# A change to a kernel

A Trainium2 kernel in raw Bass. Each change is traced through the code before it is run; then its result is given, and at the end why.

## The inputs

From the reference program:

~~~python
D_MODEL = 1024
BATCH = 1
SEQ = 512
DEPTH = 2
RW_HEADS = 8
RW_HEAD_DIM = 64
RW_WIDTH = RW_HEADS * RW_HEAD_DIM
RW_DECAY_RANK = 64
RW_ICLR_RANK = 64
RW_GATE_RANK = 128
RW_COLS = 3 * RW_WIDTH + RW_DECAY_RANK + RW_ICLR_RANK + RW_GATE_RANK
RW_GN_EPS = 64e-5
RET_HEADS = 4
RET_QK_DIM = 64
RET_V_DIM = 128
RET_QK_WIDTH = RET_HEADS * RET_QK_DIM
RET_V_WIDTH = RET_HEADS * RET_V_DIM
RET_COLS = 2 * RET_QK_WIDTH + 2 * RET_V_WIDTH
RET_CHUNK = 128
ROPE_BASE = 10000.0
SG_GROUPS = 4
SG_CHUNK = 128
SG_WIDTH = 512
SG_GROUP_DIM = SG_WIDTH // SG_GROUPS
SG_COLS = 2 * SG_WIDTH
N_BRANCH = 3
BRANCH_WIDTH = 512
GATE_COLS = N_BRANCH * D_MODEL
IN_COLS = RW_COLS + RET_COLS + SG_COLS + GATE_COLS
D_FF = 2816
CONV_WIDTH = 3
EPS = 1e-6
DEPTH_2 = 1
MEM_LEN = 256
HEAD_DIM = 64
CONV_CH = D_MODEL // 4
ATTN_HEADS = (3 * D_MODEL // 4) // HEAD_DIM
ATTN_WIDTH = ATTN_HEADS * HEAD_DIM
MIX_WIDTH = CONV_CH + ATTN_WIDTH
IN_WIDTH = 2 * CONV_CH + 3 * ATTN_WIDTH
MEM_HEADS = 4
def setup_inputs(seed=0):
    out = dict(first_inputs(seed))
    for name, value in second_inputs(seed + 1).items():
        if name != "x":
            out[name + "_2"] = value
    return out
def setup_inputs(seed=0):
    import zlib
    import numpy as np
    out = dict(_drawn_inputs(seed))
    spreads = {}
    factors = {'rw_w_up': 8.0,
     'rw_a0': 2.961,
     'rw_k_k': 3.79,
     'rw_k_a': 2.928,
     'rw_lnx_g': 2.936,
     'sg_ln_g': 3.261,
     'sg_ln_b': 5.347,
     'conv_ln_g_2': 3.464,
     'conv_ln_b_2': 4.935,
     'conv_out_g_2': 4.209,
     'xattn_norm_g_2': 8.0,
     'mem_norm_g_2': 8.0,
     'b_group_2': 26.408,
     'b_router_2': 58.08,
     'final_norm_g_2': 7.918,
     'moe_norm_g_2': 8.0}
    for name, (base, spread) in spreads.items():
        noise = np.random.default_rng([zlib.crc32(name.encode()), seed]).standard_normal(out[name].shape)
        drawn = base * np.exp(spread * noise) if base else spread * noise
        out[name] = __import__('jax').numpy.asarray(drawn.astype(out[name].dtype))
    for name, factor in factors.items():
        out[name] = (out[name] * factor).astype(out[name].dtype)
    return out
~~~

## The kernel

This version passes the check below. Parts that the changes do not touch are left out, as marked.

~~~python
from contextlib import ExitStack
import numpy as np
import concourse.bass as bass
from concourse import mybir
F32 = mybir.dt.float32
F32R = mybir.dt.float32r
ALU = mybir.AluOpType
ACT = mybir.ActivationFunctionType
AX = mybir.AxisListType
P = 128
D = 1024
S = 512
KD = D // P
# ... lines 14 to 23 left out
DECAY = float(np.exp(-0.5))
# ... lines 25 to 32 left out
MEM_LEN = 256
# ... lines 34 to 38 left out
TWO_PI = (6.28125, 0.0019353032, 2 * np.pi - 6.28125 - 0.0019353032)
# ... lines 40 to 100 left out
    act.activation(out, sums, ACT.Ln, bias=eps, scale=scale).then_inc(sem, 1)
# ... lines 102 to 142 left out
def front_phase(nc, T, f, stale, weights, layer, R, homes, y_ret, y_sg, back, W, rec, Q):
# ... lines 144 to 146 left out
    B = FrontWork(nc, T, homes)
# ... lines 148 to 152 left out
    with ExitStack() as ctx:
# ... lines 154 to 213 left out
        def _(pool):
# ... lines 215 to 232 left out
            pool.sem_inc(f["w_lo"], 2)
# ... lines 234 to 525 left out
        def _(dve):
            link = Chain(dve, f["clock"])
            def rotate(t):
# ... lines 529 to 532 left out
                dve.sem_inc(f["rotated"], 1)
# ... lines 534 to 547 left out
            def shift(t, n, d):
# ... lines 549 to 577 left out
            def bias_group(group):
# ... lines 579 to 584 left out
                dve.sem_inc(f["biased"], 1)
# ... lines 586 to 606 left out
            def betas(j):
# ... lines 608 to 614 left out
                if j == PAIRS - 1:
                    dve.sem_inc(rec["operands_ready"], 1)
# ... lines 617 to 629 left out
            def scale_tables():
                dve.wait_ge(f["ret_loaded"], 32)
                for e in range(2):
                    nc.vector.tensor_tensor(B.cossin[:, e, :], B.cossin[:, e, :], B.r[:, :], ALU.mult).then_inc(
                        f["tables_scaled"], 1)
                dve.wait_ge(f["tables_scaled"], 2)
# ... lines 636 to 648 left out
            scale_tables()
# ... lines 650 to 658 left out
            for h in range(RET_HEADS):
                decays(h)
                if h == 3:
                    shift(12, 12, B.sg_tmp[:, 0, :])
                    shift(13, 13, B.sg_tmp[:, 1, :])
# ... lines 664 to 885 left out
        n, part = chunk_part(slot)
# ... lines 887 to 912 left out
        n, part = chunk_part(slot)
# ... lines 914 to 926 left out
        if g is not None and t in TURNS:
# ... lines 928 to 946 left out
    link = Chain(dve, q["clock"])
# ... lines 948 to 959 left out
        n, part = chunk_part(slot)
# ... lines 961 to 1066 left out
def back_phase(nc, T, f, q, stale, layer, R, y_ret, y_sg, B, Q, late, gain):
# ... lines 1068 to 1094 left out
    with nc.Block() as block:
# ... lines 1096 to 1154 left out
        def _(pe):
            beneath = recurrence_tensor(nc, T, pe, q, Q)
            def passes(n, bank, hi, lo, cols, start, stop):
                for k, (x_hi, x_lo) in enumerate(zip(hi, lo)):
                    nc.tensor.matmul(bank, B.w_hi[:, n % 2, k, :], x_hi[:, cols], start=start and k == 0, stop=False)
                for k, (x_hi, x_lo) in enumerate(zip(hi, lo)):
                    nc.tensor.matmul(bank, B.w_hi[:, n % 2, k, :], x_lo[:, cols], start=False, stop=False)
                pe.wait_ge(f["w_lo"], n + 1)
                for k, (x_hi, x_lo) in enumerate(zip(hi, lo)):
# ... lines 1164 to 1232 left out
            def sum_squares(x, first):
                nc.tensor.matmul(T.ps[6][:, :], T.ones[:, :], x, start=first, stop=not first).then_inc(f["x_summed"], 1)
# ... lines 1235 to 1286 left out
            def sum_next(m):
# ... lines 1288 to 1293 left out
                nc.tensor.matmul(T.ps[6][:, :], T.ones[:, :], x, start=(m == KD - 2),
# ... lines 1295 to 1582 left out
def shared(nc, ctx, dram):
    def sb(name, *shape):
        return ctx.enter_context(nc.sbuf_tensor(name, [P, *shape], F32))
    T = Named()
    T.dram = dram
    T.xT = sb("xT", KD, S)
    T.hT_home = next_home(nc)
    T.hT = sb("hT", KD, S)
    T.w_home = next_home(nc)
    T.w = sb("w", 2, 12 * 256)
    T.ident, T.head_ones, T.ones = sb("ident", P), sb("head_ones", P), sb("ones", P)
    T.lc, T.scalars, T.g2 = sb("layer_cols", NLCOL), sb("scalars", 4), sb("gains2", NGCOL)
    T.ng = sb("next_gain", KD)
    T.eps = lambda e: T.scalars[:, (EPS, GN_EPS, LN_EPS).index(e):][:, 0:1]
    T.half_17ln2 = T.scalars[:, 3:4]
    T.ps = [ctx.enter_context(nc.psum_tensor(f"bank{i}", [P, 512], F32)) for i in range(8)]
# ... lines 1599 to 1602 left out
    T.h_hi = over(nc, T.hT_home, "h_hi", KD, S, dt=F32R)
    T.h_lo = ctx.enter_context(nc.sbuf_tensor(f"h_lo_{nc.next_id()}", [P, KD, S], F32R))
    T.ng2 = over(nc, next_home(nc) + 133 * 1024, "next_gains", 2 * KD)
    T.gain_sum = over(nc, next_home(nc) + 98 * 1024, "gain_sum", S)
    T.next_hi_home = next_home(nc) + 114 * 1024
    T.next_hi = over(nc, T.next_hi_home, "next_hi", 2, KD, P, dt=F32R)
    T.w_lo = over(nc, T.next_hi_home + 8 * 1024, "w_lo", 2, KD, P, dt=F32R)
# ... lines 1610 to 1613 left out
def start_phase(nc, T, sems):
    with nc.sbuf_tensor([P, KD, S], F32) as sq, nc.Block() as block:
# ... lines 1616 to 1629 left out
        def _(pool):
            nc.gpsimd.memset(T.ones[:, :], 1.0).then_inc(sems["ones_ready"], 1)
# ... lines 1632 to 1649 left out
        def _(pe):
            pe.wait_ge(sems["ones_ready"], 1)
            for k in range(KD):
                pe.wait_ge((sems["squared_act"], sems["squared_pool"])[k % 2], k // 2 + 1)
                nc.tensor.matmul(T.ps[6][:, :], T.ones[:, :], sq[:, k, :], start=(k == 0), stop=(k == KD - 1))
# ... lines 1655 to 1673 left out
    T.spilled = nc.dram_tensor("spilled", (P, KD, S), F32).ap()
# ... lines 1675 to 1679 left out
        with ExitStack() as rw:
            homes = []
            def keep(name, *shape):
                homes.append(next_home(nc))
                return rw.enter_context(nc.sbuf_tensor(f"{name}_{layer}", [P, *shape], F32))
            y_ret, y_sg, y_rw = (keep(n, 4, S) for n in ("y_ret", "y_sg", "y_rw"))
            R = Named()
            R.up = lambda: pick4(d["rw_up"], layer)
            R.p = keep("rw_p", RW_T, S)
            R.alpha, R.runs = keep("rw_alpha", PAIRS, S), keep("rw_runs", PAIRS, NCH, C + 1)
            rw.enter_context(nc.sbuf_tensor(f"rw_gap_{layer}", [P, S - PAIRS * NCH], F32))
            R.beta, R.bonus = keep("rw_beta", PAIRS, S), keep("rw_bonus", PAIRS, S)
            R.masks = over(nc, homes[0] + 131 * 1024 + 256, "rw_masks", LEVELS + 5, C)
            R.rho, R.kappa = R.p[:, 0:4, :], R.p[:, 4:8, :]
            R.y = R.p[:, 8:12, :]
            rest = next_home(nc)
            W, Q = BackWork(nc, T, homes[0]), Recurrence(nc, T, homes[0], R)
            with nc.sbuf_tensor(f"front_spare_{layer}", [P, 28 * 256], F32):
                late = front_phase(nc, T, front, stale, w_in, layer, R, (*homes[1:8], rest), y_ret, y_sg, back, W, rec, Q)
            with nc.sbuf_tensor(f"back_rest_{layer}", [P, 47 * 256], F32):
                back_phase(nc, T, back, rec, front, layer, R, y_ret, y_sg, W, Q, late, gain("norm2_g"))
    T.after_layers = back
MID_CHUNKS = 31
MID_JOBS = 2 * MID_CHUNKS
MID_TOKENS = (3, 6, 9, 15, 16, 17, 18)
MEM_K, MEM_V, OUT_2, CROSS, CROSS_OUT = 22, 30, 38, 46, 54
PAIR_JOBS = (4, 8, 10, 14, 16, 20)
TURNED = tuple(n for first in PAIR_JOBS for n in (first, first + 1))
V_JOBS = (7, 13, 19)
ATT_PAIRS = 6
ATT_STEPS = tuple(range(8, 22)) + (23, 24, 25, 26, 28, 29, 30, 31, 33, 34)
ATT_VALUES = tuple(ATT_STEPS[4 * g] for g in range(1, ATT_PAIRS)) + (35,)
TAPS_FIRST, TAPS_STEPS = 6, 15
BAND = 3 * P + S
# ... lines 1714 to 1720 stand in the diff
            "conv_squared conv_total out_rooted conv_normed conv_hi conv_lo "
            "x_added zx_hi zx_lo zx_squared zx_added zx_summed cross_rooted cross_turned cross_scaled "
            "x_scored x_maxed x_exped x_normed x_swung x_swung_act x_swung_dve x_out o_hi o_lo "
            "route_loaded xg_ready xg_last sq_ready sq_added logits_summed logits_taken token_logits columns_summed "
            "r_rooted tile_turned tile_hi tile_lo chain chosen_ready ranked")
class MidWork:
    def __init__(self, nc, T, home):
        def at(skip, name, *shape, dt=F32):
            return over(nc, home + int(skip * 1024), "mid_" + name, *shape, dt=dt)
        self.w_hi, self.w_lo = at(0, "w_hi", 2, KD, P, dt=F32R), at(8, "w_lo", 2, KD, P, dt=F32R)
        self.qk, self.table, self.rot_tmp = at(16, "qk", 3, 2, S), at(28, "table", 2, S), at(32, "rot_tmp", S)
        self.a_sum, self.band = at(34, "a_sum", S), at(36.5, "band", BAND)
        self.swapped = self.rot_tmp, at(103, "swapped", S)
        self.sc, self.pT, self.v = at(40, "sc", 2, 4, S), at(56, "pT", 2, 4, S), at(72, "v", 4, ATT_W)
        self.ag, self.padded = at(84, "ag", 4, S), at(92, "padded", 2, S + CONV_KERNEL - 1)
        self.par = at(96.5, "par", 2, CONV_KERNEL + 3)
        self.mem_k, self.a, self.mem_v = at(97, "mem_k", KD, MEM_LEN), at(105, "a", 3, S), at(111, "mem_v", 2, D)
        self.mem_hi = at(119, "mem_hi", KD, MEM_LEN, dt=F32R)
        self.r, self.r1, self.sq = at(127, "r", S), at(129, "r1", S), at(131, "sq", S)
        self.rm = self.r1[:, 0:MEM_LEN]
        self.r_col, self.rm_col = at(133, "r_col", 4), at(133.03125, "rm_col", 2)
        self.st, self.rxs = at(133.125, "st", 2, 3, 8), at(133.3125, "rxs", 2, 4)
        self.mem_lo = [over(nc, T.w_home + (12 * s + KD) * 1024, "mid_mem_lo", 4, MEM_LEN, dt=F32R) for s in (0, 1)]
        self.pos, self.ang = at(40, "pos", S, dt=mybir.dt.int32), at(42, "ang", S)
        self.turns, self.inv = at(44, "turns", S), at(54, "inv", 2)
        self.mem, self.mem_sq = at(56, "mem", KD, MEM_LEN), at(64, "mem_sq", KD, MEM_LEN)
        self.zx_hi, self.zx_lo = at(40, "zx_hi", KD, S, dt=F32R), at(56, "zx_lo", KD, S, dt=F32R)
        self.zx_sum = self.table[:, 0, :]
        self.x_sq_out = lambda k: (self.sq, self.a_sum)[k % 2][:, :]
        self.q, self.x_pT, self.x_sc = at(72, "q", KD, S), at(16, "x_pT", 2, 2, S), at(88, "x_sc", 2, 4, MEM_LEN)
class Routing:
    def __init__(self, nc, T, home):
        E, G = N_EXPERTS, N_GROUPS
        top = [home]
# ... lines 1755 to 1767 left out
        self.before, self.slots = then("before", P), then("slots", SLOTS)
# ... lines 1769 to 1791 left out
def mid_phase(nc, T, f, stale, home, M, moe):
    B = MidWork(nc, T, home)
# ... lines 1794 to 1814 left out
    def mem_lo(k):
        return B.mem_lo[k // 4][:, k % 4, :]
# ... lines 1817 to 1825 left out
    with nc.Block() as block:
        @block.sync
        def _(sync):
# ... lines 1829 to 1831 left out
            sync.dma_start(B.pos[:, :], T.dram["positions"].to_broadcast([P, S])).then_inc(f["tables_loaded"], 16)
            sync.dma_start(B.inv[:, :], T.dram["rope_inv"]).then_inc(f["tables_loaded"], 16)
# ... lines 1834 to 1845 left out
                        swap_halves(sync, B.swapped[i % 2][:, :], pair(n), f["swapped"][i % 2])
                if c == OUT_2 // 2 + 2:
                    sync.wait_ge(f["done"], OUT_2)
                    for dst, src in ((M.wr[:, :, :], T.dram["router_w"]),
                                     (M.bias[:, :], T.dram["router_b"].to_broadcast([P, W])),
                                     (M.iota[:, :], T.dram["iota"][:, 0:E]), (M.before[:, :], T.dram["before"]),
                                     (M.slots[:, :], T.dram["iota"])):
                        sync.dma_start(dst, src).then_inc(f["route_loaded"], 16)
            sync.wait_ge(f["done"], CROSS_OUT + 1)
            for _ in fetch_up(sync, T, moe, M, 0):
                pass
            sync.wait_ge(f["done"], MID_JOBS)
            fetch_down(sync, T, moe, M, 0)
        @block.gpsimd
        def _(pool):
            def low(n):
                if n >= 2:
                    pool.wait_ge(f["w_hi"], n - 1)
                nc.gpsimd.tensor_tensor(split(B.w_lo, n), raw(n), split(B.w_hi, n).bitcast(F32),
                                        ALU.subtract).then_inc(f["w_lo"], 1)
            def add_tile(k):
                pool.wait_ge(f["sq_ready"], k + 1)
                if k == 0:
                    nc.gpsimd.tensor_copy(M.sq_sum[:, :], M.sq[:, 0, :]).then_inc(f["sq_added"], 1)
                else:
                    pool.wait_ge(f["sq_added"], k)
                    nc.gpsimd.tensor_tensor(M.sq_sum[:, :], M.sq_sum[:, :], M.sq[:, k % 2, :], ALU.add).then_inc(
                        f["sq_added"], 1)
            def times_cos(n):
                i = TURNED.index(n)
                pool.wait_ge(f["scaled_tables"], 1)
                pool.wait_ge(f["swapped"][i % 2], 64 * (i // 2 + 1))
                nc.gpsimd.tensor_tensor(pair(n), pair(n), B.table[:, 0, :], ALU.mult).then_inc(f["cos_done"], 1)
            def add_squares(g):
# ... lines 1880 to 1898 stand in the diff
                    add_squares(summed_pair(n))
                if n > CROSS_OUT:
                    add_tile(n - CROSS_OUT - 1)
        @block.tensor
        def _(pe):
            def columns(n, bank, hi, lo, ks, start, stop):
                first, last = ks[0], ks[-1]
                for k in ks:
                    nc.tensor.matmul(bank, B.w_hi[:, n % 2, k, :], hi(k), start=start and k == first, stop=False)
                for k in ks:
                    nc.tensor.matmul(bank, B.w_hi[:, n % 2, k, :], lo(k), start=False, stop=False)
                pe.wait_ge(f["w_lo"], n + 1)
                for k in ks:
                    mm = nc.tensor.matmul(bank, B.w_lo[:, n % 2, k, :], hi(k), start=False, stop=stop and k == last)
                return mm
            def feature_job(n, hi, lo, width=S, hook=None, late_hook=None):
                c, t = n // 2, n % 2
                bank = T.ps[t][:, 0:width]
                pe.wait_ge(f["took"][t], c)
                if n >= 2:
                    pe.wait_ge(f["w_hi"], n - 1)
                w, todo = split(B.w_hi, n), range(NEXT_READY if n == 0 else 0, KD)
                for k in todo:
                    if n == MEM_K and k == 0:
                        pe.wait_ge(f["mem_hi"], KD)
                    nc.tensor.matmul(bank, w[:, k, :], hi(k), start=(k == 0), stop=False, skip_group_check=n == 0)
                if hook is not None:
                    hook()
                for k in todo:
                    if n == MEM_K and k == 0:
                        pe.wait_ge(f["mem_lo"], KD)
                    nc.tensor.matmul(bank, w[:, k, :], lo(k), start=False, stop=False, skip_group_check=n == 0)
                if late_hook is not None:
                    late_hook()
# ... lines 1933 to 1959 left out
                    if t == 0 and o == 0:
                        pe.wait_ge(f["took"][b], c)
                    for lhs, w in ((hi_of, hi), (lo_of, hi), (hi_of, lo)):
                        if w is lo and m == 0:
                            pe.wait_ge(f["w_lo"], n + 1)
                        for k in range(half):
                            mm = nc.tensor.matmul(bank, lhs(half * t + k)[:, m * P:m * P + P], w[:, k, :],
                                                  start=t == 0 and o == 0 and k == 0 and lhs is hi_of and w is hi,
                                                  stop=t == 1 and k == half - 1 and w is lo
                                                  and (o == 1 or tiles == 2))
                mm.then_inc(f["done"], 1)
            def out_job(n):
                t = n % 2
                hi, lo = (lambda k: T.h_hi[:, k, :]), (lambda k: T.h_lo[:, k, :])
                pe.wait_ge(f["took"][t], n // 2)
                pe.wait_ge(f["w_hi"], n - 1)
                if n == OUT_2:
                    pe.wait_ge(f["a_hi"], ATT_PAIRS)
                    pe.wait_ge(f["early_lo"], 3)
                    pe.wait_ge(f["a_lo"], ATT_PAIRS - 3)
                    pe.wait_ge(f["conv_hi"], 2)
                    pe.wait_ge(f["conv_lo"], 2)
                    pe.wait_ge(f["swung_act"], 4 * ATT_PAIRS)
                    pe.wait_ge(f["swung_dve"], 4 * ATT_PAIRS)
                columns(n, T.ps[t][:, :], hi, lo, range(2, KD), True, True)
                columns(n, T.ps[2 + t][:, :], hi, lo, range(2), True, True).then_inc(f["done"], 1)
            def sum_x():
                nc.tensor.matmul(T.ps[3][:, :], T.ones[:, :], T.gain_sum[:, :], start=True, stop=True).then_inc(
                    f["x_summed"], 1)
            def turn_r():
                pe.wait_ge(f["r_ready"], 1)
                for m in range(4):
                    mm = nc.tensor.matmul(T.ps[5][:, m:m + 1], B.r[0:1, m * P:m * P + P], T.ones[0:1, 0:1],
# ... lines 1993 to 2001 stand in the diff
                for m in range(2):
                    mm = nc.tensor.matmul(T.ps[5][:, m:m + 1], B.rm[0:1, m * P:m * P + P], T.ones[0:1, 0:1],
                                          start=(m == 0), stop=(m == 1), skip_group_check=True)
                mm.then_inc(f["mem_turned"], 1)
            def scores(g, s):
                if s == 0:
                    pe.wait_ge(f["rotated"], 2 * g + 2)
                    pe.wait_ge(f["swung_act"], 4 * g)
                    pe.wait_ge(f["swung_dve"], 4 * g)
                    if g == 0:
                        pe.wait_ge(f["mem_taken"], 1)
                else:
                    pe.wait_ge(f["masked"], 8 * g + 4)
                for m in (2 * s, 2 * s + 1):
                    for u, q in enumerate(heads):
                        mm = nc.tensor.matmul(T.ps[2 + 2 * (m % 2) + u][:, :], B.qk[q, g % 3, 0, m * P:m * P + P],
                                              B.qk[q, g % 3, 1, :], start=True, stop=True)
                    mm.then_inc(f["scored"], 1)
            def swing(g, u):
                if u == 0:
                    pe.wait_ge(f["masked"], 8 * g + 8)
                else:
                    pe.wait_ge(f["swung_act"], 4 * g + 2)
                    pe.wait_ge(f["swung_dve"], 4 * g + 2)
                pe.wait_ge(f[("normed", "normed_act")[u]], 4 * g + 4)
                for j in range(4):
                    for m in range(4):
                        mm = nc.tensor.transpose(T.ps[2 + j][:, m * P:m * P + P], B.sc[:, u, m, j * P:j * P + P],
                                                 T.ident[:, :])
                    mm.then_inc(f["swung"], 1)
            def values(g):
                pe.wait_ge(f["swung_act"], 4 * g + 4)
                pe.wait_ge(f["swung_dve"], 4 * g + 4)
# ... lines 2035 to 2041 left out
                for j in range(4):
                    for u, q in enumerate(heads):
# ... lines 2044 to 2047 left out
            def sum_conv():
                pe.wait_ge(f["conv_done"], 1)
                for t in range(2):
                    mm = nc.tensor.matmul(T.ps[7][:, :], T.ones[:, :], acc[:, t, :], start=(t == 0), stop=(t == 1))
                mm.then_inc(f["conv_summed"], 1)
            def sum_conv_squares(ready, done):
                pe.wait_ge(f[ready], 2)
                for t in range(2):
                    mm = nc.tensor.matmul(T.ps[7][:, :], T.ones[:, :], act_gate[:, t, :], start=(t == 0),
                                          stop=(t == 1))
                mm.then_inc(f[done], 1)
            def sum_a():
                pe.wait_ge(f["a_added"], ATT_PAIRS - 1)
                pe.wait_ge(f["out_rooted"], 1)
                nc.tensor.matmul(T.ps[7][:, :], T.ones[:, :], B.a_sum[:, :], start=True, stop=True).then_inc(
                    f["a_total"], 1)
            def sum_zx(o):
# ... lines 2065 to 2069 left out
                nc.tensor.matmul(T.ps[7][:, :], T.ones[:, :], B.x_sq_out(KD - 1) if o else B.zx_sum, start=(o == 0),
                                 stop=(o == 1)).then_inc(f["zx_summed"], 1)
            def turn_cross():
                pe.wait_ge(f["cross_rooted"], 2)
                for m in range(4):
                    mm = nc.tensor.matmul(T.ps[6][:, m:m + 1], B.r[0:1, m * P:m * P + P], T.ones[0:1, 0:1],
                                          start=(m == 0), stop=(m == 3), skip_group_check=True)
                mm.then_inc(f["cross_turned"], 1)
            def cross_scores(h):
# ... lines 2079 to 2084 left out
                for m in range(4):
                    for e in range(2):
                        mm = nc.tensor.matmul(T.ps[first + m // 2][:, (m % 2) * MEM_LEN:(m % 2 + 1) * MEM_LEN],
# ... lines 2088 to 2154 left out
            mem = (lambda k: B.mem_hi[:, k, :]), mem_lo
            zx = (lambda k: B.zx_hi[:, k, :]), (lambda k: B.zx_lo[:, k, :])
            o = (lambda k: T.h_hi[:, k, :]), (lambda k: T.h_lo[:, k, :])
            for n in range(CROSS_OUT):
# ... lines 2159 to 2162 left out
                elif n < MEM_V:
                    feature_job(n, *mem, width=MEM_LEN)
# ... lines 2165 to 2207 left out
            def turn_logits():
# ... lines 2209 to 2213 left out
                for m in range(4):
                    nc.tensor.matmul(T.ps[5][:, m:m + 1], M.sq_sum[:, m * P:m * P + P], T.ones[:, 0:1],
                                     start=(m == 0), stop=False, skip_group_check=True)
            def score_last_tile():
                pe.wait_ge(f["sq_ready"], KD)
                for m in range(4):
                    mm = nc.tensor.matmul(T.ps[5][:, m:m + 1], M.sq[:, last % 2, m * P:m * P + P], T.ones[:, 0:1],
# ... lines 2221 to 2227 left out
            def rank():
# ... lines 2229 to 2232 left out
                for n in range(3):
                    mm = nc.tensor.matmul(T.ps[1][:, (n + 1) * E:4 * E], T.ones[:, :],
# ... lines 2235 to 2237 left out
                for n in range(4):
                    mm = nc.tensor.matmul(T.ps[6][:, 0:E], T.ones[:, :], M.chosen[:, n, :], start=(n == 0),
# ... lines 2240 to 2255 left out
        def _(act):
# ... lines 2257 to 2290 left out
            def split_mem():
                act.wait_ge(f["mem_loaded"], 16)
                for k in range(KD):
                    nc.scalar.activation(B.mem_hi[:, k, :], B.mem[:, k, :], ACT.Identity,
                                         scale=gain("mem_norm_g_2", k)).then_inc(f["mem_hi"], 1)
                for k in range(KD):
                    nc.scalar.activation(B.mem_sq[:, k, :], B.mem[:, k, :], ACT.Square).then_inc(f["mem_squared"], 1)
# ... lines 2298 to 2329 left out
            def cross_exps(h):
                act.wait_ge(f["x_maxed"], h + 1)
                for m in range(4):
                    nc.scalar.activation(B.x_sc[:, h % 2, m, :],
                                         T.ps[2 + 2 * (h % 2) + m // 2][:, (m % 2) * MEM_LEN:(m % 2 + 1) * MEM_LEN],
                                         ACT.Exp, bias=B.st[:, h % 2, 1, m:m + 1], scale=B.rxs[:, 0, m:m + 1],
                                         accum_out=B.st[:, h % 2, 2, m:m + 1]).then_inc(f["x_exped"], 1)
            def cross_take(h):
                act.wait_ge(f["x_swung"], 2 * h + 1)
                nc.scalar.copy(B.x_pT[:, h % 2, 0, :], T.ps[6][:, :]).then_inc(f["x_swung_act"], 1)
            def cross_high(h):
                for e in range(2):
                    act.wait_ge(f["x_out"], 2 * h + e + 1)
                    nc.scalar.copy(T.h_hi[:, 2 * h + e, :], T.ps[2 + 2 * (h % 2) + e][:, :]).then_inc(f["o_hi"], 1)
            def weigh_tile(k):
                act.wait_ge(f["took"][k % 2], (CROSS_OUT + k) // 2 + 1)
                if k < last:
                    if k >= 2:
                        act.wait_ge(f["logits_summed"], k - 1)
                        act.wait_ge(f["tile_turned"], k - 1)
                    nc.scalar.activation(M.xg[:, k % 2, :], xT[:, k, :], ACT.Identity,
                                         scale=gain("moe_norm_g_2", k)).then_inc(f["xg_ready"], 1)
                if k >= 2:
                    act.wait_ge(f["sq_added"], k - 1)
                nc.scalar.activation(M.sq[:, k % 2, :], xT[:, k, :], ACT.Square).then_inc(f["sq_ready"], 1)
            def high_tile(k):
                act.wait_ge(f["tile_turned"], k + 1)
                nc.scalar.copy(M.tile(M.h_hi, k), T.ps[2 + k % 3][:, :].rearrange("p (m c) -> p m c", m=4)).then_inc(
                    f["tile_hi"], 1)
            for n in range(MID_JOBS):
                act.wait_ge(f["done"], n + 1)
                frees_both = n in V_JOBS or (MEM_V <= n < OUT_2 and n % 2 == 1)
                if frees_both:
                    take(n)
                high(n + 2)
                if not frees_both:
# ... lines 2366 to 2374 stand in the diff
                if n == 3:
                    split_mem()
                if n == 4:
                    act.wait_ge(f["gate_scaled"], 2)
                    for t in range(2):
                        nc.scalar.activation(act_gate[:, t, :], act_gate[:, t, :], ACT.Sigmoid).then_inc(
                            f["gate_sig"], 1)
                if n == 5:
                    act.wait_ge(f["r_turned"], 1)
                    nc.scalar.copy(B.r_col[:, :], T.ps[5][:, 0:4]).then_inc(f["r_taken"], 1)
                if n == 6:
                    act.wait_ge(f["mem_summed"], 1)
                    act.wait_ge(f["x_scaled"], KD)
                    root("mem_rooted", 0, B.rm, T.ps[4][:, 0:MEM_LEN], 1.0 / D, EPS)
                if n == 7:
                    act.wait_ge(f["mem_turned"], 1)
                    nc.scalar.copy(B.rm_col[:, :], T.ps[5][:, 0:2]).then_inc(f["mem_taken"], 1)
                g, step = att_step(n)
                if step in (0, 1):
                    exps(g, step)
                    normalise(g, step)
                if step in (2, 3):
                    take_swung(g, step - 2)
                if summed_pair(n) is not None:
                    put(summed_pair(n))
                if n == 22:
                    early_a()
                if n == 25:
                    act.wait_ge(f["var_summed"], 1)
                    root("conv_rooted", 0, conv_root, T.ps[7][:, :], 1.0 / CONV_CH, LN_EPS)
                if n == 28:
                    act.wait_ge(f["conv_scaled"], 2)
                    for t in range(2):
                        nc.scalar.activation(acc[:, t, :], acc[:, t, :], ACT.Silu).then_inc(f["conv_silu"], 1)
# ... lines 2409 to 2425 left out
                                         scale=gain("xattn_norm_g_2", k)).then_inc(f["zx_hi"], 1)
                    if k >= 2:
                        act.wait_ge(f["zx_added"], max(1, k - 2))
                    nc.scalar.activation(B.x_sq_out(k), xT[:, k, :], ACT.Square).then_inc(f["zx_squared"], 1)
                if n == CROSS:
                    act.wait_ge(f["zx_summed"], 2)
                    root("cross_rooted", 0, B.r[:, :], T.ps[7][:, :], 1.0 / D, EPS)
                if n == CROSS + 1:
                    act.wait_ge(f["cross_turned"], 1)
                    for e, scale in enumerate((1 / 16, -1 / 16)):
                        nc.scalar.mul(B.rxs[:, e, :], T.ps[6][:, 0:4], scale).then_inc(f["cross_scaled"], 1)
                if CROSS < n < CROSS_OUT:
                    h = (n - CROSS - 1) // 2
                    if n % 2:
                        cross_exps(h)
                        if h:
                            cross_high(h - 1)
                    else:
                        cross_take((n - CROSS - 2) // 2)
                if n == CROSS_OUT - 1:
                    cross_take(3)
                    cross_high(3)
                if n >= CROSS_OUT:
                    weigh_tile(n - CROSS_OUT)
                if n >= CROSS_OUT + 2:
                    high_tile(n - CROSS_OUT - 2)
                if n == MID_JOBS - 2:
                    act.wait_ge(f["logits_summed"], last)
                    nc.scalar.copy(M.lgT[0:W, :], T.ps[6][0:W, :]).then_inc(f["logits_taken"], 1)
                    nc.scalar.activation(M.scratch[:, :], T.ones[:, 0:1], ACT.Ln)
            act.wait_ge(f["columns_summed"], 1)
            rsqrt(nc.scalar, f["r_rooted"], 0, M.r[:, :], T.ps[5][:, 0:4], 1.0 / D, T.eps(EPS))
            high_tile(last - 1)
            high_tile(last)
# ... lines 2460 to 2489 stand in the diff
                for k in range(KD):
                    nc.vector.scalar_tensor_tensor(out=xT[:, k, :], in0=xT[:, k, :], scalar=gain("final_g", k),
                                                   in1=B.r1[:, :], op0=ALU.mult, op1=ALU.mult).then_inc(
                                                       f["x_scaled"], 1)
            def scale_tables():
                dve.wait_ge(f["tables"], 2)
                dve.wait_ge(f["r_ready"], 1)
                link(nc.vector.tensor_tensor(B.table[:, 0, :], B.table[:, 0, :], B.r[:, :], ALU.mult))
                link(nc.vector.scalar_tensor_tensor(out=B.table[:, 1, :], in0=B.table[:, 1, :],
                                                    scalar=B.inv[:, 1:2], in1=B.r[:, :], op0=ALU.mult,
                                                    op1=ALU.mult))
                dve.sem_inc(f["scaled_tables"], 1)
            def low_mem():
                for k in range(KD):
                    dve.wait_ge(f["mem_hi"], k + 1)
                    nc.vector.scalar_tensor_tensor(out=mem_lo(k), in0=B.mem[:, k, :], scalar=gain("mem_norm_g_2", k),
                                                   in1=B.mem_hi[:, k, :].bitcast(F32), op0=ALU.mult,
                                                   op1=ALU.subtract).then_inc(f["mem_lo"], 1)
            def half_turn(n):
                i = TURNED.index(n)
                dve.wait_ge(f["swapped"][i % 2], 64 * (i // 2 + 1))
                nc.vector.tensor_tensor(B.swapped[i % 2][:, :], B.swapped[i % 2][:, :], B.table[:, 1, :],
                                        ALU.mult).then_inc(f["half_rotated"], 1)
            def finish_turn(n):
                i = TURNED.index(n)
                dve.wait_ge(f["half_rotated"], i + 1)
                dve.wait_ge(f["cos_done"], i + 1)
                nc.vector.tensor_tensor(pair(n), pair(n), B.swapped[i % 2][:, :], ALU.add).then_inc(f["rotated"], 1)
            def mask_scores(g, s):
                if g == 0 and s == 0:
                    dve.wait_ge(f["band_loaded"], 16)
                for u in range(2):
                    for m in (2 * s, 2 * s + 1):
# ... lines 2523 to 2606 left out
            def take_mem_k(n):
                dve.wait_ge(f["mem_rooted"], 2)
                dve.wait_ge(f["done"], n + 1)
                nc.vector.tensor_tensor(B.mem_k[:, n - MEM_K, :], T.ps[n % 2][:, 0:MEM_LEN], B.rm,
                                        ALU.mult).then_inc(f["took"][n % 2], 1)
            def add_mixed(n):
# ... lines 2613 to 2618 left out
                dve.sem_inc(f["took"][t], 1)
# ... lines 2620 to 2665 left out
            def choose():
                step = Chain(dve, f["chain"])
                v, E_ = nc.vector, [P, 4, E]
                dve.wait_ge(f["token_logits"], 1)
                dve.wait_ge(f["r_rooted"], 2)
                step(v.tensor_tensor(M.lg[:, :, :], T.ps[7][:, 0:4 * W].rearrange("p (m w) -> p m w", m=4),
                                     M.r[:, :].unsqueeze(2).to_broadcast([P, 4, W]), ALU.mult))
                step(v.tensor_tensor(M.lg[:, :, :], M.lg[:, :, :], M.bias[:, :].unsqueeze(1).to_broadcast([P, 4, W]),
                                     ALU.add))
                gl, el = M.lg[:, :, 0:G], M.lg[:, :, G:W]
                def first_max(x, width, best, tie, hot, holds=ALU.is_equal):
                    step(v.tensor_reduce(best[:, :, :], x, AX.X, ALU.max))
                    step(v.tensor_tensor(tie[:, :, :], x, best[:, :, :].to_broadcast([P, 4, width]), ALU.is_equal))
                    step(v.scalar_tensor_tensor(out=tie[:, :, :], in0=tie[:, :, :], scalar=-100.0,
                                                in1=M.iota[:, 0:width].unsqueeze(1).to_broadcast([P, 4, width]),
                                                op0=ALU.mult, op1=ALU.add))
                    step(v.tensor_reduce(M.t2[:, :, :], tie[:, :, :], AX.X, ALU.min))
                    step(v.tensor_tensor(hot[:, :, :], tie[:, :, :], M.t2[:, :, :].to_broadcast([P, 4, width]), holds))
                first_max(gl, G, M.m0, M.gt, M.goh, ALU.is_gt)
                step(v.scalar_tensor_tensor(out=M.em[:, :, :].rearrange("p m (g e) -> p m g e", g=G),
                                            in0=M.goh[:, :, :].unsqueeze(3).to_broadcast([P, 4, G, E // G]),
                                            scalar=-1e30, in1=el.rearrange("p m (g e) -> p m g e", g=G),
                                            op0=ALU.mult, op1=ALU.add))
                first_max(M.em[:, :, :], E, M.m1, M.tie, M.oh1)
                step(v.scalar_tensor_tensor(out=M.em[:, :, :], in0=M.oh1[:, :, :], scalar=-2e30, in1=M.em[:, :, :],
                                            op0=ALU.mult, op1=ALU.add))
                first_max(M.em[:, :, :], E, M.m2, M.tie, M.oh2)
                v.tensor_tensor(M.chosen[:, :, :], M.oh1[:, :, :], M.oh2[:, :, :], ALU.add).then_inc(
                    f["chosen_ready"], 1)
                dve.wait_ge(f["chosen_ready"], 1)
                step(v.tensor_scalar(M.tie[:, :, :], M.chosen[:, :, :], -BIG, BIG, ALU.mult, ALU.add))
                low_tile(last - 1)
                low_tile(last)
                dve.wait_ge(f["ranked"], 1)
                step(v.tensor_tensor(M.place[:, :, :], T.ps[1][:, 0:4 * E].rearrange("p (m e) -> p m e", m=4),
                                     M.tie[:, :, :], ALU.add))
# ... lines 2702 to 2712 stand in the diff
                    low_mem()
                if n == 5:
                    dve.wait_ge(f["conv_loaded"], 16)
                    gate_conv()
                if MEM_K <= n < MEM_V:
                    take_mem_k(n)
                if OUT_2 <= n < CROSS:
                    add_mixed(n)
                if n >= CROSS_OUT:
                    dve.wait_ge(f["done"], n + 1)
                    nc.vector.tensor_tensor(xT[:, n - CROSS_OUT, :], xT[:, n - CROSS_OUT, :], T.ps[n % 2][:, :],
                                            ALU.add).then_inc(f["took"][n % 2], 1)
                g, step = att_step(n)
                last_pair = n - 2 >= PAIR_JOBS[-1]
                if last_pair and step in (2, 3):
                    take_swung(g, step - 2)
                if n - 2 in TURNED:
                    half_turn(n - 2)
                if step in (0, 1):
                    mask_scores(g, step)
                    normalise_first(g, step)
                if n - 2 in TURNED:
                    finish_turn(n - 2)
                if step in (0, 1):
                    invert_second(g, step)
                if step in (2, 3) and not last_pair:
                    take_swung(g, step - 2)
                if summed_pair(n) is not None and summed_pair(n) >= 3:
                    put(summed_pair(n))
                if n == 29:
                    early_a()
                if 0 <= n - TAPS_FIRST < TAPS_STEPS:
                    tap(2 * (n - TAPS_FIRST))
                    tap(2 * (n - TAPS_FIRST) + 1)
                if n == TAPS_FIRST + TAPS_STEPS:
                    tap(CONV_KERNEL - 1)
                    dve.wait_ge(f["tapped"], 2 * CONV_KERNEL)
                    dve.sem_inc(f["conv_done"], 1)
# ... lines 2751 to 2789 left out
def experts_phase(nc, T, sems, stale, M, quads, first_quad, first=False):
# ... lines 2791 to 2795 left out
    with nc.Block() as block:
# ... lines 2797 to 2826 left out
        def _(pool):
# ... lines 2828 to 2842 left out
            if first:
                pool.sem_inc(sems["sel_ready"], 1)
# ... lines 2845 to 2853 left out
        def _(pe):
# ... lines 2855 to 2904 left out
            def sum_last(k):
                pe.wait_ge(sems["x_squared"], k + 1)
                nc.tensor.matmul(y_banks[0][:, :], T.ones[:, :], M.out_sq[:, k % 4, :], start=(k == 0),
# ... lines 2908 to 2942 left out
            def more_credits():
                for name, credit in (("up_half", 1), ("up_done", 1), ("down_done", 2), ("added", 4)):
                    pe.sem_inc(sems[name], credit)
            for name in ("hg_act", "hg_dve"):
                pe.sem_inc(sems[name], 1)
# ... lines 2948 to 2980 left out
        def _(act):
# ... lines 2982 to 3000 left out
            nc.scalar.activation(M.scratch[:, :], T.ones[:, 0:1], ACT.Silu)
            silu(0, 0, 0)
            for q, s, more in quads_and_more(act):
                for b in range(2):
# ... lines 3005 to 3023 left out
                    else:
                        nc.scalar.activation(M.scratch[:, :], T.ones[:, 0:1], ACT.Ln)
# ... lines 3026 to 3034 left out
        def _(dve):
# ... lines 3036 to 3069 left out
            def count_rounds(step):
                v = nc.vector
                for r in range(1, MOE_ROUNDS):
                    step(v.tensor_scalar(M.many[:, r - 1, :], M.qm[:, :], float(SLOTS * r), None, ALU.is_gt))
# ... lines 3074 to 3110 left out
def next_places_phase(nc, stale, M):
    with nc.Block() as block:
# ... lines 3113 to 3116 left out
        def _(dve):
            nc.vector.tensor_scalar(M.place[:, :, :], M.place[:, :, :], float(-SLOTS), None, ALU.add)
# ... lines 3119 to 3159 left out
        T = shared(nc, ctx, dram)
        T.sems = shared_sems(nc, ctx)
# ... lines 3162 to 3193 left out
def ret_tables():
    f4 = np.float32
    inv = 1.0 / (f4(10000.0) ** np.linspace(0.0, 1.0, 32, dtype=f4))
    ang = (np.arange(S, dtype=f4)[:, None] * inv[None, :]).astype(f4)
# ... lines 3198 to 3202 left out
    return {"ret_cossin": np.stack([rep(np.cos(ang)), sign * rep(np.sin(ang))], 1).astype(f4),
            "ret_decay": (decay * 64 ** -0.5).astype(f4)}
def layout(a):
# ... lines 3206 to 3213 left out
    g1, one = by_feature(a["norm1_g"]), np.ones((L, P, KD), np.float32)
# ... lines 3215 to 3248 left out
    out["memT"] = np.ascontiguousarray(a["mem_2"][0].reshape(MEM_LEN, KD, P).transpose(2, 1, 0))
    inv = 1.0 / (np.float32(10000.0) ** (np.arange(32, dtype=np.float32) * np.float32(2.0 / 64)))
    out["rope_inv"] = np.concatenate([np.tile(inv.astype(np.float32), 4)[:, None], rotary_sign()], axis=1)
# ... lines 3252 to 3276 left out
~~~

## The check

Each version is built for the chip and then run in the instruction-level simulator with its race detector on. The run must end, and the outputs must be finite and agree with the reference within bounds. A version can fail by a data race, a semaphore race, a deadlock, NaN or inf, wrong values, a read of memory that it has not written, or a refusal by the build. The simulator fills memory that was never written with NaN and refuses most reads of bytes that still belong to an earlier tile.

## Change 1, to the kernel above

~~~diff
--- before.py
+++ after.py
@@ -1714,7 +1714,7 @@
 MID_SEMS = ("w_full*2 w_hi w_lo done took*2 tables_loaded band_loaded conv_loaded mem_loaded clock "
             "x_summed first_rooted both_summed both_rooted r_ready x_scaled "
             "angles tables scaled_tables swapped*2 half_rotated cos_done rotated r_turned r_taken "
-            "mem_hi mem_lo mem_squared mem_sq_added mem_summed mem_rooted mem_turned mem_taken "
+            "mem_hi mem_lo mem_squared mem_summed mem_rooted mem_turned mem_taken "
             "scored masked maxed exped normed_act inverted normed swung swung_act swung_dve summed "
             "a_kept a_squared a_added a_total a_rooted a_hi a_lo early_lo "
             "gate_scaled gate_sig tapped conv_done conv_summed centred var_summed conv_rooted conv_scaled conv_silu "
@@ -1880,19 +1880,10 @@
                 pool.wait_ge(f["a_squared"], g + 1)
                 nc.gpsimd.tensor_tensor(B.a_sum[:, :], B.a_sum[:, :], B.sq[:, :], ALU.add).then_inc(f["a_added"], 1)
                 pool.wait_ge(f["a_added"], g)
-            def add_mem_square(k):
-                pool.wait_ge(f["mem_squared"], k + 1)
-                if k > 1:
-                    pool.wait_ge(f["mem_sq_added"], k - 1)
-                nc.gpsimd.tensor_tensor(B.mem_sq[:, 0, :], B.mem_sq[:, 0, :], B.mem_sq[:, k, :], ALU.add).then_inc(
-                    f["mem_sq_added"], 1)
             pool.sem_inc(f["w_lo"], 2)
             for n in range(MID_JOBS):
                 if 2 <= n + 1 < MID_JOBS:
                     low(n + 1)
-                if n in (3, 4, 5):
-                    for k in range(*((1, 4), (4, 6), (6, KD))[n - 3]):
-                        add_mem_square(k)
                 if n - 1 in TURNED:
                     times_cos(n - 1)
                 if summed_pair(n):
@@ -1993,9 +1984,11 @@
                                           start=(m == 0), stop=(m == 3), skip_group_check=True)
                 mm.then_inc(f["r_turned"], 1)
             def sum_mem():
-                pe.wait_ge(f["mem_sq_added"], KD - 1)
-                nc.tensor.matmul(T.ps[4][:, 0:MEM_LEN], T.ones[:, :], B.mem_sq[:, 0, :], start=True,
-                                 stop=True).then_inc(f["mem_summed"], 1)
+                for k in range(KD):
+                    pe.wait_ge(f["mem_squared"], k + 1)
+                    mm = nc.tensor.matmul(T.ps[4][:, 0:MEM_LEN], T.ones[:, :], B.mem_sq[:, k, :], start=(k == 0),
+                                          stop=(k == KD - 1))
+                mm.then_inc(f["mem_summed"], 1)
             def turn_mem():
                 pe.wait_ge(f["mem_rooted"], 2)
                 pe.wait_ge(f["r_taken"], 1)
@@ -2366,9 +2359,9 @@
                     take(n)
                 if n == 1:
                     root("first_rooted", 0, B.r1[:, :], T.ps[6][:, :], 1.0 / D, EPS)
+                if n == 2:
                     act.wait_ge(f["both_summed"], 1)
                     root("both_rooted", 0, B.r[:, :], B.r[:, :], 1.0 / D, EPS)
-                if n == 2:
                     act.wait_ge(f["angles"], 1)
                     for e in range(2):
                         nc.scalar.activation(B.table[:, e, :], B.table[:, e, :], ACT.Sin).then_inc(f["tables"], 1)
@@ -2460,30 +2453,29 @@
         @block.vector
         def _(dve):
             link = Chain(dve, f["clock"])
-            def make_tables():
-                ang, turns = B.ang, B.turns
+            def begin_angles():
                 dve.wait_ge(f["tables_loaded"], 32)
-                link(nc.vector.tensor_copy(ang[:, :], B.pos[:, :]))
-                link(nc.vector.tensor_scalar(ang[:, :], ang[:, :], B.inv[:, 0:1], None, ALU.mult))
-                for e, shift in enumerate((np.pi / 2, 0.0)):
-                    r = B.table[:, e, :]
-                    link(nc.vector.tensor_scalar(turns[:, :], ang[:, :], float(shift), float(1 / (2 * np.pi)), ALU.add,
-                                                 ALU.mult))
-                    link(nc.vector.tensor_scalar(turns[:, :], turns[:, :], 12582912.0, None, ALU.add))
-                    link(nc.vector.tensor_scalar(turns[:, :], turns[:, :], -12582912.0, None, ALU.add))
-                    link(nc.vector.scalar_tensor_tensor(out=r, in0=turns[:, :], scalar=-TWO_PI[0], in1=ang[:, :],
-                                                        op0=ALU.mult, op1=ALU.add))
-                    for part in TWO_PI[1:]:
-                        link(nc.vector.scalar_tensor_tensor(out=r, in0=turns[:, :], scalar=-part, in1=r, op0=ALU.mult,
-                                                            op1=ALU.add))
-                    link(nc.vector.tensor_scalar(r, r, float(shift), None, ALU.add))
-                    link(nc.vector.tensor_scalar(r, r, 3.1415925, -3.1415925, ALU.min, ALU.max))
-                dve.sem_inc(f["angles"], 1)
-            def combine_roots():
+                link(nc.vector.tensor_copy(B.ang[:, :], B.pos[:, :]))
+                link(nc.vector.tensor_scalar(B.ang[:, :], B.ang[:, :], B.inv[:, 0:1], None, ALU.mult))
+            def make_angles(e):
+                ang, turns, r, shift = B.ang, B.turns, B.table[:, e, :], (np.pi / 2, 0.0)[e]
+                link(nc.vector.tensor_scalar(turns[:, :], ang[:, :], float(shift), float(1 / (2 * np.pi)), ALU.add,
+                                             ALU.mult))
+                link(nc.vector.tensor_scalar(turns[:, :], turns[:, :], 12582912.0, None, ALU.add))
+                link(nc.vector.tensor_scalar(turns[:, :], turns[:, :], -12582912.0, None, ALU.add))
+                link(nc.vector.scalar_tensor_tensor(out=r, in0=turns[:, :], scalar=-TWO_PI[0], in1=ang[:, :],
+                                                    op0=ALU.mult, op1=ALU.add))
+                for part in TWO_PI[1:]:
+                    link(nc.vector.scalar_tensor_tensor(out=r, in0=turns[:, :], scalar=-part, in1=r, op0=ALU.mult,
+                                                        op1=ALU.add))
+                link(nc.vector.tensor_scalar(r, r, float(shift), None, ALU.add))
+                link(nc.vector.tensor_scalar(r, r, 3.1415925, -3.1415925, ALU.min, ALU.max))
+            def combine_sums():
                 dve.wait_ge(f["x_summed"], 1)
                 dve.wait_ge(f["first_rooted"], 2)
                 link(nc.vector.tensor_tensor(B.r[:, :], T.ps[3][:, :], B.r1[:, :], ALU.mult))
                 nc.vector.tensor_tensor(B.r[:, :], B.r[:, :], B.r1[:, :], ALU.mult).then_inc(f["both_summed"], 1)
+            def combine_roots():
                 dve.wait_ge(f["both_rooted"], 2)
                 nc.vector.tensor_tensor(B.r[:, :], B.r[:, :], B.r1[:, :], ALU.mult).then_inc(f["r_ready"], 1)
             def scale_x():
@@ -2702,11 +2694,15 @@
                 v.tensor_tensor(M.sel[:, 0, :, :].rearrange("p m (e s) -> p m e s", e=4),
                                 M.slots[:, :].unsqueeze(1).unsqueeze(1).to_broadcast([P, 4, 4, SLOTS]),
                                 M.place[:, :, 0:4].unsqueeze(3).to_broadcast([P, 4, 4, SLOTS]), ALU.is_equal)
-            make_tables()
+            begin_angles()
+            make_angles(0)
+            combine_sums()
+            make_angles(1)
+            dve.sem_inc(f["angles"], 1)
+            combine_roots()
+            scale_tables()
             link(nc.vector.memset(B.padded[:, :, :], 0.0))
-            combine_roots()
             scale_x()
-            scale_tables()
             for n in range(MID_JOBS):
                 if n == 3:
                     scale_gates()
~~~

### Trace

1. Hunks in order.
- `MID_SEMS` drops `mem_sq_added`.
- Pool loses `add_mem_square` and its calls at n = 3, 4, 5 (buffer `B.mem_sq`).
- PE `sum_mem` becomes eight matmuls over `B.mem_sq[:, k, :]` into `T.ps[4][:, 0:256]`, each behind `mem_squared`.
- ACT moves the `both_rooted` root from n == 1 to n == 2, ahead of the `angles` wait and the two Sin.
- DVE `make_tables` splits into `begin_angles` and `make_angles(e)`; `combine_roots` splits into `combine_sums` and `combine_roots`. Buffers: `ang`, `turns`, `table`, `r`, `r1`, bank 3.
- DVE prologue is reordered: `scale_tables` now precedes the `padded` memset and `scale_x`.

2. Semaphore removal. The printed incrementer and the two printed waiters (pool and `sum_mem`) all go in the same change. No printed line names `mem_sq_added` afterwards. Lines left out could, but none is shown.

3. `sum_mem` operands and values. `split_mem` at ACT n == 3 writes `B.mem_sq[:, k, :]` for k = 0..7, each with `.then_inc(f["mem_squared"], 1)`. PE waits 1 before k = 0, 4 before k = 3, 8 before k = 7. ACT alone increments and runs strict FIFO, so count k+1 means slice k is complete. Both operands are fp32 in SBUF, 128 partitions, with 256 output columns, 1 KiB of a 2 KiB bank. Flags: k = 0 start, k = 7 stop. The old result was the ones-product of the slice sum; the new one is the sum of the ones-products, equal up to rounding. Slice 0 is no longer overwritten by the pool, so it holds only its own square and is counted once.

4. Can another group's start clear bank 4 in the middle? The Trainium skill's PSUM page says a start clears bits over the whole bank and the quadrants written. The eight matmuls are consecutive on PE. The jobs around it use only `T.ps[0]` and `T.ps[1]`. Scores touch banks 2 to 5, but `scores(0, 0)` first waits `mem_taken`, which follows `mem_turned`, `mem_rooted` and `mem_summed`. `mm.then_inc(f["mem_summed"], 1)` hangs on k = 7, the last matmul, and matmuls complete in order. ACT at n == 6 reads bank 4 only after that. Clean.

5. Who reuses the bytes of `mem_sq`? It sits at 64 to 72 KiB, which is the second half of `pT` (56 to 72). `pT` is filled by `take_swung`, first at step 2, n = 10. That follows `swung` increments from PE transposes issued after `sum_mem`, so the PE reads are over. `B.mem` at 56 to 64 is read by ACT squares, which PE has waited for through `mem_squared` 8, and by DVE `low_mem` at an early loop trip. That DVE read is unchanged. The removed pool reads leave no obligation behind.

6. Does the new wait in `sum_mem` close a cycle? The old count of 7 needed pool trip n = 5, whose `low(6)` needs `w_hi` 5, on top of all eight squares. The new wait needs only the squares, which come from ACT n == 3 after `done` 4 and `mem_loaded`. It is strictly weaker than the old condition. Pool trips 3, 4, 5 lose waits and gain none.

7. ACT and DVE around the roots, by hand.
- ACT n = 1: `done` 2, `high(3)`, take, first root giving `first_rooted` 2.
- DVE: `tables_loaded` 32, two links, eight links of `make_angles(0)`, then `x_summed` 1 and `first_rooted` 2, products into `B.r`, `both_summed` 1, eight links for e = 1, `angles` 1, then the wait for `both_rooted` 2.
- ACT n = 2: `done` 3, `both_summed` met, root giving `both_rooted` 2, `angles` met, Sin twice giving `tables` 2.
- DVE: `r_ready` 1, `scale_tables` past `tables` 2 and `r_ready` 1.
DVE raises `angles` before it waits for `both_rooted`, so ACT's second wait in n == 2 is fed without ACT's root in n == 2.

8. Does `done` 3 depend on anything DVE now withholds until later? Job 2 needs `took[0]` 1 and `w_hi` 1 and `w_lo` 3. ACT's `high(2)` at n = 0 supplies the split; the pool starts with `w_lo` 2 and adds one in `low(2)` at trip 1. None of this passes through DVE on the printed lines.
The delicate one is `turn_r`, which waits `r_ready`. If it hooked into job 2, PE would wait for `r_ready` before `done` 3, while ACT needs `done` 3 to root. The call site is among lines left out. ACT takes `r_turned` at n == 5. The companion pattern is visible: `mem_rooted` comes at ACT n == 6 and `mem_turned` is taken at n == 7, so `turn_mem` cannot sit before the end of job 6. A `turn_r` near job 5 would fit its consumer, but this remains unseen.

9. Same-engine hazards on DVE. In `combine_sums` the first product is a `link`, and the next instruction reads `B.r` immediately, as in the removed text. `Chain`'s body is unseen; that pair is unchanged. The second product is not linked. Following it, `make_angles(1)` touches `ang`, `turns` (44 to 46) and `table[:, 1, :]` (30 to 32), disjoint from `r` at 127 and `r1` at 129. The next DVE access of `B.r` is in `combine_roots`, after `both_rooted` 2, itself after ACT saw `both_summed`. Ordered both ways.
`turns` is reused between e = 0 and e = 1, all through links. `table[:, 0, :]` finishes before `combine_sums`; ACT touches it only after `angles`.
`scale_tables` reads `B.r` after its own `r_ready` wait, and `B.inv` was loaded under `tables_loaded`.

10. Bank 3 is read by `combine_sums` after `x_summed`. PE's printed later writers there begin with scores from n = 8, which follow `mem_taken`. That follows ACT's `both_summed` wait at n == 2 in ACT's own order, so the read has finished. Bank 6 is still read by ACT at n == 1.

11. `scale_x` now runs after `scale_tables`, hence after `done` 3. Its `r1` reads must precede ACT's write of `B.rm`, which is `r1[:, 0:256]`. ACT n == 6 has `act.wait_ge(f["x_scaled"], KD)` before that root. DVE needs only ACT n = 2 for `scale_x`, so no loop. The `padded` memset is linked and precedes the printed DVE `gate_conv` at n == 5. `table` users: pool waits `scaled_tables`; DVE `half_turn` follows linked writes. Moving the Sin's companions changes no value.

12. Weighing. The riskiest new access is PE reading `mem_sq` directly; `pe.wait_ge(f["mem_squared"], k + 1)` closes its start, and the `swung` chain its end. The reordered prologue has no cycle on printed lines. The remaining doubt is the unseen hook position of `turn_r` and other early users of `r_ready`, whose failure would be a deadlock. The forecast is a pass.

Verdict before the run: it passes the check (chance of passing: 87 in 100).

### Result

The version passed the check.

## Why change 1 passed

A near version failed with a data race:

~~~text
RaceCondition: Single-core race (core 0)
READ(w_lo_58_59) without proper synchronization with prior op WRITE(mid_r1_19579_19580) which is Activation instruction #1005, but this READ is only synchronized with Activation instructions through #1002.
Prior Instruction I-22504 : ACT Activation out=[dt.float32@mid_r1_19579_19580_set:[[512, 128], [1, 512]]] in=[dt.float32@bank6_set:[[512, 128], [1, 512]], dt.float32@scalars_set:[[4, 128], [1, 1]], 0.0009765625, 0] func=ActivationFunctionType.Ln  update:S[mid_first_rooted]++1
[cut]
~~~

From that version to this one:

~~~diff
--- before.py
+++ after.py
@@ -2358,5 +2358,5 @@
                 if not frees_both:
                     take(n)
-                if n == 0:
+                if n == 1:
                     root("first_rooted", 0, B.r1[:, :], T.ps[6][:, :], 1.0 / D, EPS)
                 if n == 2:
~~~

The early norm roots are the place that could break most easily. `self.r` is at 127 KiB and `self.r1` at 129 KiB of the mid layout. `T.w_lo` is placed at `T.next_hi_home + 8 * 1024`, which is 122 KiB past a base, and takes 8 KiB, so its slot for job 1 covers 126 to 130 KiB. If both bases agree (mid `home` is left out), that slot overlaps all of `r` and the first KiB of `r1`. The near message confirms the overlap of `r1`: `READ(w_lo_58_59)` against `WRITE(mid_r1_19579_19580)`.

In the near version `root("first_rooted", ...)` stood under `if n == 0:`, behind only `done` 1, while job 1 still had its low weights to read. The message shows the read synchronized only through Activation #1002, not the write #1005. That the reader is PE in job 1 is likely, since the message as printed does not name it.

Here the root stands under `if n == 1:`, after `act.wait_ge(f["done"], n + 1)`, so `done` 2 puts the reads first. The moved `combine_sums` writes `B.r` only after `first_rooted` 2, so the same line covers it. The rule, that an overwrite must be ordered with the other user's read, comes from the message and the code.

The new `sum_mem` reads are ordered by `mem_squared`, and the other bank and wait orders hold as printed.

On a chip. No chip run of this version is shown, and a pass in the simulator leaves that open.

The trace in hindsight. The forecast was right. Steps 3 to 7 close the eight matmuls and the split roots. Steps 7 and 9 are incomplete: they order the writes of `r1` and `B.r` among ACT and DVE but never ask who still reads those bytes as `T.w_lo`. Step 7 does recite "`done` 2" before the first root, the order that protects them, without naming that purpose. Step 8 rested on the left-out call site of `turn_r`, and step 9 on the unseen body of `Chain`. The result settles that no deadlock comes from `turn_r` and that the checker finds no race in these places on the run it made.

To carry over. When a root or table computation in a phase's first jobs is moved, compute which handed-over buffers lie under its output bytes, and check that the gating `done` count comes after the last read of them.
